# A change to a kernel

A Trainium2 kernel in Tile for eight cores. Each change is traced through the code before it is run; then its result is given, and at the end why.

## The inputs

From the reference program:

~~~python
D_MODEL = 1024
BATCH = 1
SEQ = 1024
DEPTH = 1
N_META = 16
BLOCK = 128
SB_HEADS = 8
SB_HEAD_DIM = 64
SB_WIDTH = SB_HEADS * SB_HEAD_DIM
HG_HEADS = 4
HG_EXPAND = 128
HG_HEAD_DIM = 128
HG_F_WIDTH = HG_HEADS * HG_EXPAND
HG_WIDTH = HG_HEADS * HG_HEAD_DIM
MIX_WIDTH = SB_WIDTH + HG_WIDTH
IN_WIDTH = 3 * SB_WIDTH + 2 * HG_F_WIDTH + 2 * HG_WIDTH
D_FF = -(-8 * D_MODEL // (3 * 256)) * 256
RMS_EPS = 1e-6
kernel_name = "hymba_stickbreak_hgrn2_hybrid"
_drawn_inputs = setup_float32
def setup_float32(seed: int = 0) -> dict:
    key = jax.random.key(0)
    ks = jax.random.split(key, 16)
    f32 = jnp.float32
    nrm = lambda k, shape, s: jax.random.normal(k, shape, f32) * s
    return {
        "x": nrm(ks[0], (BATCH, SEQ, D_MODEL), 1.0),
        "meta_tokens": nrm(ks[1], (N_META, D_MODEL), 1.0),
        "norm1_g": 1.0 + nrm(ks[2], (DEPTH, D_MODEL), 0.02),
        "w_in": nrm(ks[3], (DEPTH, D_MODEL, IN_WIDTH), D_MODEL ** -0.5),
        "sb_norm_g": 1.0 + nrm(ks[4], (DEPTH, SB_WIDTH), 0.02),
        "hg_norm_g": 1.0 + nrm(ks[5], (DEPTH, HG_WIDTH), 0.02),
        "hg_lb_logits": nrm(ks[6], (DEPTH + 1, HG_F_WIDTH), 0.5),
        "w_out": nrm(ks[7], (DEPTH, MIX_WIDTH, D_MODEL), MIX_WIDTH ** -0.5),
        "norm2_g": 1.0 + nrm(ks[8], (DEPTH, D_MODEL), 0.02),
        "w_gate": nrm(ks[9], (DEPTH, D_MODEL, D_FF), D_MODEL ** -0.5),
        "w_up": nrm(ks[10], (DEPTH, D_MODEL, D_FF), D_MODEL ** -0.5),
        "w_down": nrm(ks[11], (DEPTH, D_FF, D_MODEL), D_FF ** -0.5),
        "final_norm_g": 1.0 + nrm(ks[12], (D_MODEL,), 0.02),
    }
def setup_float32(seed=0):
    import zlib
    import numpy as np
    out = dict(_drawn_inputs(seed))
    spreads = {}
    factors = {'sb_norm_g': 4.888, 'hg_norm_g': 7.726, 'norm2_g': 4.975, 'final_norm_g': 2.889}
    for name, (base, spread) in spreads.items():
        noise = np.random.default_rng([zlib.crc32(name.encode()), seed]).standard_normal(out[name].shape)
        drawn = base * np.exp(spread * noise) if base else spread * noise
        out[name] = __import__('jax').numpy.asarray(drawn.astype(out[name].dtype))
    for name, factor in factors.items():
        out[name] = (out[name] * factor).astype(out[name].dtype)
    return out
def setup_inputs():
    return {k: jnp.asarray(v).astype(jnp.bfloat16) for k, v in setup_float32(0).items()}
~~~

## The kernel

This version passes the check below.

~~~python
from concourse import mybir
import concourse.bass as bass
from concourse.kernels.custom_comms.mesh import tile_mesh_alltoall_device, tile_mesh_allgather_device
AF = mybir.ActivationFunctionType
OP = mybir.AluOpType
AX = mybir.AxisListType
BF = mybir.dt.bfloat16
FP = mybir.dt.float32
U16 = mybir.dt.uint16
GROUPS = [list(range(8))]
EPS = 1e-6
NEG = -30000.0
DFF = 2816
NF = 22
LNEXP = "natural_log_exp_and_others"
def input_shard_spec():
    return {
        "hg_lb_logits": (None, ("core_a", "core_b")),
        "sb_norm_g": (None, ("core_a", "core_b", "hbm")),
        "hg_norm_g": (None, ("core_a", "core_b", "hbm")),
    }
def kernel(tc, ins, outs):
    nc = tc.nc
    V, S, P, T, Y = nc.vector, nc.scalar, nc.gpsimd, nc.tensor, nc.sync
    pid = Y.partition_id()
    x_d = ins["x"][0]
    w_in_d = ins["w_in"][0].rearrange("(k p) c -> p k c", p=128)
    w_out_d = ins["w_out"][0]
    w_gate_d = ins["w_gate"][0].rearrange("(k p) f -> p k f", p=128)
    w_up_d = ins["w_up"][0].rearrange("(k p) f -> p k f", p=128)
    w_down_d = ins["w_down"][0].rearrange("(k p) f -> p k f", p=128)
    main_cm = tc.sbuf_pool(name="main", bufs=1)
    main = main_cm.__enter__()
    ps_cm = tc.psum_pool(name="ps", bufs=1)
    ps = ps_cm.__enter__()
    p1_cm = tc.sbuf_pool(name="p1", bufs=1, side="right")
    p1 = p1_cm.__enter__()
    def mm_tile():
        return ps.tile([128, 512], FP, tag="mm", bufs=4, name="mm")
    def tp_tile():
        return ps.tile([128, 1024], BF, tag="tp", bufs=2, name="tp")
    S.preload_act_table_set(LNEXP)
    wg = main.tile([128, 8, DFF], BF, name="wg")
    xt = {}
    xp = {}
    def load_x(c):
        if c % 2 == 0:
            xp[c // 2] = main.tile([128, 2 if c < 8 else 1, 1024], BF, tag=f"x{c // 2}", bufs=1, name="xt")
        t = xp[c // 2][:, c % 2, :]
        if c == 0:
            P.memset(t[0:112, :], 0.0)
            Y.dma_start(out=t[112:128, :], in_=ins["meta_tokens"][:, :])
        else:
            Y.dma_start(out=t, in_=x_d[(c - 1) * 128 : c * 128, :])
        xt[c] = t
    wi = main.tile([128, 8, 576], BF, tag="wi", bufs=1, name="wi")
    W_F, W_HQ, W_QK, W_N = 0, 128, 256, 384
    g1 = main.tile([128, 8], BF, name="g1")
    for c in range(5):
        load_x(c)
    Y.dma_start(out=wi[:, :, 0:128], in_=w_in_d[:, :, bass.ds((pid // 2) * 128 + 2048, 128)])
    Y.dma_start(out=wi[:, :, 128:256], in_=w_in_d[:, :, bass.ds((pid // 2) * 128 + 1536, 128)])
    for i, base in enumerate((0, 512, 3072, 2560, 1024)):
        Y.dma_start(
            out=wi[:, :, 256 + 64 * i : 320 + 64 * i], in_=w_in_d[:, :, bass.ds(pid * 64 + base, 64)]
        )
    for c in range(5, 9):
        load_x(c)
    S.dma_start(out=g1[:], in_=ins["norm1_g"][0].rearrange("(k p) -> p k", p=128))
    lbl = main.tile([128, 2], BF, name="lbl")
    S.dma_start(out=lbl[:], in_=ins["hg_lb_logits"].rearrange("r p -> p r"))
    hgain = main.tile([128, 1], BF, name="hgain")
    Y.dma_start(out=hgain[0:64, :], in_=ins["hg_norm_g"].rearrange("o p -> p o"))
    Y.dma_start(out=hgain[64:128, :], in_=ins["sb_norm_g"].rearrange("o p -> p o"))
    g2 = main.tile([128, 8], BF, name="g2")
    Y.dma_start(out=g2[:], in_=ins["norm2_g"][0].rearrange("(k p) -> p k", p=128))
    gf = main.tile([128, 8], BF, name="gf")
    Y.dma_start(out=gf[:], in_=ins["final_norm_g"][:].rearrange("(k p) -> p k", p=128))
    xo = main.tile([128, 1024], BF, tag="rs", bufs=1, name="xo")
    Y.dma_start(out=xo[0:64, :], in_=x_d[bass.ds(pid * 64, 64), :])
    Y.dma_start(out=xo[64:128, :], in_=x_d[bass.ds(pid * 64 + 512, 64), :])
    wo = main.tile([128, 8, 1024], BF, name="wo")
    for q in range(2):
        sl = slice(512 * q, 512 * q + 512)
        Y.dma_start(out=wo[0:64, :, sl], in_=w_out_d[512:1024, sl].rearrange("(r p) d -> p r d", p=64))
        Y.dma_start(out=wo[64:128, :, sl], in_=w_out_d[0:512, sl].rearrange("(r p) d -> p r d", p=64))
    ident = main.tile([128, 128], BF, name="ident")
    P.memset(ident[:], 0.0)
    P.affine_select(out=ident[:], in_=ident[:], compare_op=OP.not_equal, fill=1.0, base=0, pattern=[[-1, 128]], channel_multiplier=1)
    zer = main.tile([128, 128], BF, name="zer")
    V.memset(zer[:], 0.0)
    epst = main.tile([128, 1], FP, name="epst")
    V.memset(epst[:], EPS)
    onesm = main.tile([128, 128], BF, name="onesm")
    V.memset(onesm[:], 1.0 / 1024)
    blk = main.tile([128, 128], BF, name="blk")
    V.memset(blk[:], 0.0)
    V.memset(blk[0:64, 0:64], 1.0 / 128)
    V.memset(blk[64:128, 64:128], 1.0 / 64)
    nones = main.tile([128, 128], BF, name="nones")
    V.memset(nones[:], -1.0)
    def warm(rhs, n):
        pw = mm_tile()
        for _ in range(n):
            T.matmul(pw[:], lhsT=zer[:], rhs=rhs, start=True, stop=True)
    warm(zer[:].unsqueeze(1).to_broadcast([128, 4, 128]), 12)
    lbd = main.tile([128, 8], FP, name="lbd")
    V.tensor_sub(lbd[:, 0:1], lbl[:, 0:1], lbl[:, 1:2])
    S.activation(lbd[:, 1:2], lbd[:, 0:1], AF.Exp, scale=-1.0)
    V.tensor_scalar(lbd[:, 1:2], lbd[:, 1:2], 1e18, None, op0=OP.min)
    V.tensor_scalar(lbd[:, 2:3], lbd[:, 1:2], 1.0, None, op0=OP.add)
    V.reciprocal(lbd[:, 3:4], lbd[:, 2:3])
    lb = lbd[:, 3:4]
    S.activation(lbd[:, 4:5], lbd[:, 2:3], AF.Ln)
    V.tensor_add(lbd[:, 5:6], lbd[:, 4:5], lbd[:, 0:1])
    V.tensor_scalar(lbd[:, 6:7], lbd[:, 5:6], -1.0, 0.0, op0=OP.mult, op1=OP.min)
    ln1mlb = lbd[:, 6:7]
    uT = main.tile([128, 8, 1152], BF, tag="uT", bufs=1, name="uT")
    ss1 = main.tile([128, 32], FP, name="ss1")
    def norm_tile(c):
        u = p1.tile([128, 1024], BF, tag="u", bufs=3, name="u")
        S.activation(wg[:, :, DFF - 128 : DFF], xt[c].rearrange("p (k t) -> p k t", k=8), AF.Square, accum_out=ss1[:, c : c + 1])
        S.activation(ss1[:, 10 + c : 11 + c], ss1[:, c : c + 1], AF.Ln, scale=1.0 / 1024, bias=epst[:])
        S.activation(ss1[:, 20 + c : 21 + c], ss1[:, 10 + c : 11 + c], AF.Exp, scale=-0.5)
        warm(xt[c][:, 0:512], 3)
        V.tensor_scalar(u[:], xt[c], ss1[:, 20 + c : 21 + c], None, op0=OP.mult)
        tp = tp_tile()
        for k in range(8):
            T.transpose(tp[:, k * 128 : (k + 1) * 128], u[:, k * 128 : (k + 1) * 128], ident[:])
        dst = uT[:, :, c * 128 : (c + 1) * 128]
        if c in (6, 8):
            S.copy(dst, tp[:].rearrange("p (k t) -> p k t", k=8))
        else:
            V.tensor_copy(dst, tp[:].rearrange("p (k t) -> p k t", k=8))
    def fold_w(eng, lo, hi):
        for k in range(8):
            eng.tensor_scalar(wi[:, k, lo:hi], wi[:, k, lo:hi], g1[:, k : k + 1], 1.0, op0=OP.mult, op1=OP.mult)
    QT = p1.tile([128, 1024], BF, name="QT")
    KT = p1.tile([128, 1152], BF, name="KT")
    vig = p1.tile([128, 9, 256], BF, name="vig")
    gateT = p1.tile([128, 1024], BF, name="gateT")
    KPs = [p1.tile([128, 4, 4, 128], BF, name=f"KP{h}") for h in range(2)]
    KPm = p1.tile([128, 128], BF, name="KPm")
    scTs = [p1.tile([128, 4, 128], BF, name=f"scT{h}") for h in range(2)]
    S32 = p1.tile([128, 64], FP, name="S32")
    Sb = p1.tile([128, 9, 128], BF, name="Sb")
    bcar = p1.tile([128, 1], FP, name="bcar")
    V.memset(KT[:], 0.0)
    V.memset(QT[64:128, :], 0.0)
    V.memset(vig[:, :, 128:192], 0.0)
    negm = main.tile([128, 128], BF, name="negm")
    ntri = main.tile([128, 128], BF, name="ntri")
    cmask = main.tile([128, 128], U16, name="cmask")
    def consts3():
        P.memset(negm[:], 0.0)
        P.affine_select(out=negm[:], in_=negm[:], compare_op=OP.is_gt, fill=NEG, base=0, pattern=[[1, 128]], channel_multiplier=-1)
        P.memset(ntri[:], 0.0)
        P.affine_select(out=ntri[:], in_=ntri[:], compare_op=OP.is_gt, fill=-1.0, base=0, pattern=[[1, 128]], channel_multiplier=-1)
        P.memset(cmask[:].bitcast(BF), 1.0)
        P.affine_select(out=cmask[:].bitcast(BF), in_=cmask[:].bitcast(BF), compare_op=OP.is_ge, fill=0.0, base=0, pattern=[[1, 128]], channel_multiplier=-1)
        P.memset(KPm[:], 0.0)
        P.memset(KPs[0][:], 0.0)
        P.memset(Sb[:, :, 64:128], 0.0)
        P.memset(scTs[0][:], 0.0)
        P.memset(KPs[1][:], 0.0)
        P.memset(scTs[1][:], 0.0)
        P.memset(gateT[64:128, :], 1.0)
        P.tensor_scalar(gateT[64:128, :], gateT[64:128, :], hgain[64:128, :], 1.0, op0=OP.mult, op1=OP.mult)
    def proj_T(wo_, t0, n, dst):
        for k in range(8):
            T.matmul(dst, lhsT=wi[:, k, wo_ : wo_ + 128], rhs=uT[:, k, t0 : t0 + n], start=(k == 0), stop=(k == 7))
    o_ps = {}
    def nat_tiles(cs):
        pn = mm_tile()
        for i, c in enumerate(cs):
            for k in range(8):
                T.matmul(pn[:, 256 * i : 256 * i + 192], lhsT=uT[:, k, c * 128 : (c + 1) * 128], rhs=wi[:, k, W_N : W_N + 192], start=(k == 0), stop=(k == 7))
        n = len(cs)
        pv = pn[:].rearrange("p (c w) -> p c w", c=2)
        V.tensor_copy(vig[:, cs[0] : cs[0] + n, 0:128], pv[:, 0:n, 0:128])
        S.copy(vig[:, cs[0] : cs[0] + n, 192:256], pv[:, 0:n, 128:192])
    H = [dict(), dict()]
    def hg_f(h):
        t0 = 128 + 512 * h
        lo = 0 if h == 0 else 16
        E = p1.tile([128, 528], FP, tag="E", bufs=2, name="E")
        L1 = p1.tile([128, 528], FP, tag="L1", bufs=1, name="L1")
        L2 = p1.tile([128, 528], FP, tag="L2", bufs=2, name="L2")
        if h == 0:
            pm = mm_tile()
            proj_T(W_F, 112, 16, pm[:, 0:16])
            S.activation(E[:, 0:16], pm[:, 0:16], AF.Exp, scale=-1.0)
        pf = mm_tile()
        proj_T(W_F, t0, 512, pf[:])
        S.activation(E[:, 16:528], pf[:], AF.Exp, scale=-1.0)
        V.tensor_scalar(E[:, lo:528], E[:, lo:528], 1e18, None, op0=OP.min)
        S.activation(L1[:, lo:528], E[:, lo:528], AF.Ln, scale=lb, bias=1.0)
        S.activation(L2[:, lo:528], E[:, lo:528], AF.Ln, bias=1.0)
        b = p1.tile([128, 528], FP, tag="b", bufs=1, name="b")
        if h == 0:
            V.tensor_tensor_scan(b[:], L1[:], L2[:], 0.0, op0=OP.add, op1=OP.subtract)
            V.tensor_copy(bcar[:], b[:, 527:528])
        else:
            V.tensor_copy(b[:, 15:16], bcar[:])
            V.tensor_tensor_scan(b[:, 16:528], L1[:, 16:528], L2[:, 16:528], bcar[:], op0=OP.add, op1=OP.subtract)
        H[h].update(E=E, L2=L2, b=b)
    def sb_qk(h):
        t0 = 128 + 512 * h
        if h == 0:
            pm2 = mm_tile()
            proj_T(W_QK, 112, 16, pm2[:, 0:16])
            V.tensor_copy(KT[0:64, 112:128], pm2[64:128, 0:16])
        pqk = mm_tile()
        proj_T(W_QK, t0, 512, pqk[:])
        S.activation(QT[0:64, 512 * h : 512 * h + 512], pqk[0:64, :], AF.Copy, scale=0.125)
        V.tensor_copy(KT[0:64, t0 : t0 + 512], pqk[64:128, :])
    def hg_e(h):
        t0 = 128 + 512 * h
        lo = 0 if h == 0 else 16
        E, L2, b = H[h]["E"], H[h]["L2"], H[h]["b"]
        d = p1.tile([128, 528], FP, tag="d", bufs=1, name="d")
        Qe = p1.tile([128, 512], FP, tag="Qe", bufs=1, name="Qe")
        b4 = b[:, 16:528].rearrange("p (n s) -> p n s", s=32)
        d4 = d[:, 16:528].rearrange("p (n s) -> p n s", s=32)
        V.tensor_tensor(d4, b4, b4[:, :, 15:16].to_broadcast([128, 16, 32]), op=OP.subtract)
        if h == 0:
            V.tensor_scalar(d[:, 0:16], b[:, 0:16], b[:, 15:16], None, op0=OP.subtract)
        V.tensor_scalar(d[:, lo:528], d[:, lo:528], 80.0, -80.0, op0=OP.min, op1=OP.max)
        bm = b4[:, :, 15]
        bm2 = bm.rearrange("p (c i) -> p c i", c=4)
        dec = p1.tile([128, 88], FP, tag="dec", bufs=2, name="dec")
        dec4 = dec[:, 0:64].rearrange("p (c i j) -> p c i j", c=4, i=4)
        V.tensor_tensor(
            dec4,
            bm2.unsqueeze(3).to_broadcast([128, 4, 4, 4]),
            bm2.unsqueeze(2).to_broadcast([128, 4, 4, 4]),
            op=OP.subtract,
        )
        bpv = b[:, 15:527].rearrange("p (c s) -> p c s", c=4)[:, :, 0:1]
        ben = b[:, 16:528].rearrange("p (c s) -> p c s", c=4)[:, :, 127:128]
        V.tensor_tensor(dec[:, 64:80].rearrange("p (c i) -> p c i", c=4), bm2, bpv.to_broadcast([128, 4, 4]), op=OP.subtract)
        V.tensor_tensor(dec[:, 80:84].unsqueeze(2), ben, bm2[:, :, 3:4], op=OP.subtract)
        V.tensor_tensor(dec[:, 84:88].unsqueeze(2), ben, bpv, op=OP.subtract)
        V.tensor_scalar(dec[:], dec[:], 0.0, None, op0=OP.min)
        V.tensor_tensor(L2[:, lo:528], L2[:, lo:528], d[:, lo:528], op=OP.add)
        H[h].update(d=d, dec=dec, dec4=dec4, Qe=Qe)
    def hg_e2(h):
        t0 = 128 + 512 * h
        lo = 0 if h == 0 else 16
        E, L2, d, dec, dec4, Qe = (H[h][k] for k in ("E", "L2", "d", "dec", "dec4", "Qe"))
        S.activation(dec[:], dec[:], AF.Exp)
        S.activation(Qe[:], d[:, 16:528], AF.Exp)
        S.activation(L2[:, lo:528], L2[:, lo:528], AF.Exp, scale=-1.0, bias=ln1mlb)
        pq = mm_tile()
        proj_T(W_HQ, t0, 512, pq[:])
        Qh = p1.tile([128, 512], BF, tag="Qh", bufs=2, name="Qh")
        Qx = p1.tile([128, 512], BF, tag="Qx", bufs=2, name="Qx")
        V.tensor_tensor(Qh[:], pq[:], Qe[:], op=OP.mult)
        V.tensor_tensor(
            Qx[:].rearrange("p (n s) -> p n s", s=32),
            Qh[:].rearrange("p (n s) -> p n s", s=32),
            dec[:, 64:80].unsqueeze(2).to_broadcast([128, 16, 32]),
            op=OP.mult,
        )
        Kh = p1.tile([128, 512], BF, tag="Kh", bufs=2, name="Kh")
        V.tensor_tensor(Kh[:], L2[:, 16:528], E[:, 16:528], op=OP.mult)
        if h == 0:
            V.tensor_tensor(KPm[:, 112:128], L2[:, 0:16], E[:, 0:16], op=OP.mult)
        KP = KPs[h]
        Kh4 = Kh[:].rearrange("p (c j s) -> p c j s", c=4, j=4)
        for i in (3, 0, 1, 2):
            V.tensor_tensor(
                KP[:, :, i, 0 : 32 * (i + 1)].rearrange("p c (j s) -> p c j s", s=32),
                Kh4[:, :, 0 : i + 1, :],
                dec4[:, :, i, 0 : i + 1].unsqueeze(3).to_broadcast([128, 4, i + 1, 32]),
                op=OP.mult,
            )
        H[h].update(KP=KP, Qh=Qh, Qx=Qx, dec=dec)
    def gates(h):
        tpg = tp_tile()
        for c in range(4):
            T.transpose(tpg[:, c * 128 : (c + 1) * 128], vig[:, 4 * h + 1 + c, 0:128], ident[:])
        gE = p1.tile([64, 512], FP, tag="Qe", bufs=1, name="gE")
        S.activation(gE[:], tpg[0:64, 0:512], AF.Exp, scale=-1.0)
        V.tensor_scalar(gE[:], gE[:], 1e18, None, op0=OP.min)
        S.activation(gE[:], gE[:], AF.Ln, bias=1.0)
        S.activation(gE[:], gE[:], AF.Exp, scale=-1.0)
        V.scalar_tensor_tensor(gateT[0:64, 512 * h : 512 * h + 512], tpg[0:64, 0:512], hgain[0:64, :], gE[:], op0=OP.mult, op1=OP.mult)
    def hg_mm(h):
        KP, Qh, Qx, dec = H[h]["KP"], H[h]["Qh"], H[h]["Qx"], H[h]["dec"]
        if h == 0:
            tpm = tp_tile()
            T.transpose(tpm[:, 0:128], KPm[:], ident[:])
            KNm = p1.tile([128, 128], BF, name="KNm")
            V.tensor_copy(KNm[:], tpm[:, 0:128])
            um = mm_tile()
            T.matmul(um[:, 0:64], lhsT=KNm[:], rhs=vig[:, 0, 64:128], start=True, stop=True)
            V.tensor_copy(S32[:], um[:, 0:64])
            V.tensor_copy(Sb[:, 0, 0:64], um[:, 0:64])
        tpk = tp_tile()
        for c in range(4):
            T.transpose(tpk[:, c * 128 : (c + 1) * 128], KP[:, c, 3, :], ident[:])
        KN = p1.tile([128, 512], BF, tag="KN", bufs=1, name="KN")
        V.tensor_copy(KN[:], tpk[:, 0:512])
        up = mm_tile()
        for c in range(4):
            T.matmul(up[:, c * 64 : c * 64 + 64], lhsT=KN[:, c * 128 : (c + 1) * 128], rhs=vig[:, 4 * h + 1 + c, 64:128], start=True, stop=True)
        U = p1.tile([128, 4, 64], FP, tag="U", bufs=1, name="U")
        V.tensor_tensor(U[:], up[:, 0:256].rearrange("p (c v) -> p c v", c=4), dec[:, 80:84].unsqueeze(2).to_broadcast([128, 4, 64]), op=OP.mult)
        for c in range(4):
            V.scalar_tensor_tensor(S32[:], S32[:], dec[:, 84 + c : 85 + c], U[:, c, :], op0=OP.mult, op1=OP.add)
            V.tensor_copy(Sb[:, 4 * h + c + 1, 0:64], S32[:])
        scp = mm_tile()
        for c in range(4):
            for i in range(4):
                o = c * 128 + 32 * i
                T.matmul(scp[:, o : o + 32], lhsT=KP[:, c, i, :], rhs=Qh[:, o : o + 32], start=True, stop=True)
        V.copy_predicated(scTs[h][:], cmask[:].unsqueeze(1).to_broadcast([128, 4, 128]), scp[:].rearrange("p (c t) -> p c t", c=4))
        op_ = ps.tile([128, 512], FP, tag="o", bufs=2, name="o")
        o_ps[h] = op_
        T.matmul(op_[:], lhsT=zer[:], rhs=zer[:].unsqueeze(1).to_broadcast([128, 4, 128]), start=True, stop=False, skip_group_check=True)
        for c in range(4):
            sl = slice(c * 128, (c + 1) * 128)
            T.matmul(op_[:, sl], lhsT=vig[:, 4 * h + 1 + c, 64:192], rhs=scTs[h][:, c, :], start=False, stop=False, skip_group_check=True)
            T.matmul(op_[:, sl], lhsT=Sb[:, 4 * h + c, :], rhs=Qx[:, sl], start=False, stop=False, skip_group_check=True)
    sp = {}
    def z_mm(h, j, z, n, stop):
        q0 = 512 - n
        T.matmul(z[:, 0:n], lhsT=KT[:, j * 128 : (j + 1) * 128], rhs=QT[:, 512 * h + q0 : 512 * h + 512], start=True, stop=(stop and j < 4 * h + 1), skip_group_check=True)
        if j >= 4 * h + 1:
            T.matmul(z[:, 0:128], lhsT=ident[:], rhs=negm[:], start=False, stop=stop, skip_group_check=True)
    def ncols(h, j):
        return 512 if j < 4 * h + 1 else 512 - 128 * (j - 4 * h - 1)
    def sb_sp(h):
        for j in range(4 * h + 4, -1, -1):
            n = ncols(h, j)
            z = mm_tile()
            z_mm(h, j, z, n, True)
            if h == 0:
                if j == 4:
                    spa = main.tile([128, 768], BF, tag="aT1", bufs=1, name="spa")
                    spb = main.tile([128, 1024], BF, tag="hT1", bufs=1, name="spb")
                o = {4: 0, 3: 128, 2: 384, 1: 0, 0: 512}[j]
                t = (spa if j >= 2 else spb)[:, o : o + n]
            else:
                t = p1.tile([128, n], BF, name=f"sp{h}_{j}")[:]
            S.activation(t, z[:, 0:n], AF.Softplus)
            sp[h, j] = t
    def sb_w(h):
        op_ = o_ps[h]
        R, m = None, 0
        for j in range(4 * h + 4, -1, -1):
            n = ncols(h, j)
            z = mm_tile()
            z_mm(h, j, z, n, False)
            t = sp[h, j]
            T.matmul(z[:, 0:n], lhsT=ntri[:], rhs=t, start=False, stop=R is None, skip_group_check=True)
            if R is not None:
                T.matmul(z[:, n - m : n], lhsT=nones[:], rhs=R[:, 0:m], start=False, stop=True, skip_group_check=True)
            if j >= 1:
                if R is None:
                    R = t
                else:
                    r = p1.tile([128, 512], BF, tag="R", bufs=3, name="R")
                    if n > m:
                        V.tensor_copy(r[:, 0 : n - m], t[:, 0 : n - m])
                    V.tensor_tensor(r[:, n - m : n], t[:, n - m : n], R[:, 0:m], op=OP.add)
                    R = r
                m = n
            w = p1.tile([128, 512], BF, tag="w", bufs=3, name="w")
            S.activation(w[:, 0:n], z[:, 0:n], AF.Exp)
            T.matmul(op_[:, 512 - n : 512], lhsT=vig[:, j, 128:256], rhs=w[:, 0:n], start=False, stop=(j == 0), skip_group_check=True)
    rxs = {}
    def sb_out(h):
        op_ = o_ps[h]
        pay = p1.tile([128, 8, 128], BF, tag="E", bufs=2, name="pay")
        sq = p1.tile([128, 512], BF, tag="sq", bufs=1, name="sq")
        S.activation(sq[:], op_[:], AF.Square)
        sm = mm_tile()
        T.matmul(sm[:], lhsT=blk[:], rhs=sq[:], start=True, stop=True)
        V.tensor_tensor(
            pay[:, :, 0:64], op_[:].rearrange("p (d t) -> p d t", d=8),
            gateT[:, 512 * h : 512 * h + 512].rearrange("p (d t) -> p d t", d=8), op=OP.mult,
        )
        V.tensor_copy(pay[:, :, 64:128], sm[:].rearrange("p (d t) -> p d t", d=8))
        rx = main.tile([128, 8, 128], BF, name=f"rx{h}")
        rxs[h] = rx
        tile_mesh_alltoall_device(tc, rx[:], pay[:], replica_groups=GROUPS)
    wu = {}
    def load_wg(f, n):
        Y.dma_start(out=wg[:, :, f * 128 : (f + n) * 128], in_=w_gate_d[:, :, f * 128 : (f + n) * 128])
    def wu_pair(f):
        if f < 8:
            t = main.tile([128, 8, 256], BF, tag=f"x{f // 2}", bufs=1, name="wu")[:]
        elif f < 16:
            if f == 8:
                wu["b"] = main.tile([128, 4, 8, 256], BF, tag="uT", bufs=1, name="wub")
            t = wu["b"][:, (f - 8) // 2]
        elif f < 20:
            if f == 16:
                wu["c"] = main.tile([128, 2, 8, 256], BF, tag="wi", bufs=1, name="wuc")
            t = wu["c"][:, (f - 16) // 2]
        else:
            t = main.tile([128, 8, 256], BF, name="wud")[:]
        Y.dma_start(out=t, in_=w_up_d[:, :, f * 128 : (f + 2) * 128])
        wu[f] = t[:, :, 0:128]
        wu[f + 1] = t[:, :, 128:256]
    mt = [dict(), dict()]
    xoT = main.tile([128, 8, 128], BF, name="xoT")
    def xo_transpose():
        tp = tp_tile()
        for k in range(8):
            T.transpose(tp[:, k * 128 : (k + 1) * 128], xo[:, k * 128 : (k + 1) * 128], ident[:])
        V.tensor_copy(xoT[:].rearrange("p k t -> p (k t)"), tp[:])
    def row_rstd(src, nm):
        sq = main.tile([128, 8, 64], BF, tag="sq2", bufs=1, name="sq2")
        S.activation(sq[:].rearrange("p b t -> p (b t)"), src, AF.Square)
        pm = mm_tile()
        for b in range(8):
            T.matmul(pm[:, 0:64], lhsT=onesm[:], rhs=sq[:, b, :], start=(b == 0), stop=(b == 7))
        rs = main.tile([128, 64], FP, tag="rsn", bufs=2, name="rsn")
        S.activation(rs[:], pm[:, 0:64], AF.Ln, bias=epst[:])
        S.activation(rs[:], rs[:], AF.Exp, scale=-0.5)
        return rs
    def mix(h):
        rx = rxs[h]
        rs = main.tile([128, 8, 64], FP, tag="rs", bufs=1, name="rs")
        m = rx[0:64].rearrange("p (h two) c -> p h two c", two=2)
        V.tensor_tensor(
            rs[0:64].rearrange("p (h two) c -> p h two c", two=2),
            m[:, :, 0:1, 64:128].to_broadcast([64, 4, 2, 64]),
            m[:, :, 1:2, 64:128].to_broadcast([64, 4, 2, 64]), op=OP.add,
        )
        S.activation(rs[64:128], rx[64:128, :, 64:128], AF.Ln, bias=epst[64:128, :])
        S.activation(rs[0:64], rs[0:64], AF.Ln, bias=epst[0:64, :])
        S.activation(rs[:], rs[:], AF.Exp, scale=-0.5)
        mixT = main.tile([128, 8, 64], BF, tag="mixT", bufs=1, name="mixT")
        V.tensor_tensor(mixT[:], rx[:, :, 0:64], rs[:], op=OP.mult)
        pm = mm_tile()
        for b in range(8):
            for r in range(8):
                T.matmul(pm[:, b * 64 : b * 64 + 64], lhsT=wo[:, r, b * 128 : (b + 1) * 128], rhs=mixT[:, r, :], start=(r == 0), stop=(r == 7))
        hT = main.tile([128, 8, 64], FP, tag=f"hT{h}", bufs=1, name="hT")
        V.tensor_tensor(hT[:], pm[:].rearrange("p (b t) -> p b t", b=8), xoT[:, :, 64 * h : 64 * h + 64], op=OP.add)
        rs2 = row_rstd(hT[:].rearrange("p b t -> p (b t)"), "n2")
        hg2 = main.tile([128, 8, 64], FP, tag="hg2", bufs=1, name="hg2")
        V.tensor_tensor(hg2[:], hT[:], g2[:].unsqueeze(2).to_broadcast([128, 8, 64]), op=OP.mult)
        u2T = main.tile([128, 8, 64], BF, name=f"u2T{h}")
        V.tensor_tensor(u2T[:], hg2[:], rs2[:].unsqueeze(1).to_broadcast([128, 8, 64]), op=OP.mult)
        aT = main.tile([128, NF, 64], BF, tag=f"aT{h}", bufs=1, name="aT")
        mt[h].update(hT=hT, u2T=u2T, aT=aT)
    def gate_up(h, f0, n):
        u2T, aT = mt[h]["u2T"], mt[h]["aT"]
        pg, pu = mm_tile(), mm_tile()
        for f in range(n):
            for k in range(8):
                T.matmul(pg[:, f * 64 : f * 64 + 64], lhsT=wg[:, k, (f0 + f) * 128 : (f0 + f + 1) * 128], rhs=u2T[:, k, :], start=(k == 0), stop=(k == 7))
        for f in range(n):
            for k in range(8):
                T.matmul(pu[:, f * 64 : f * 64 + 64], lhsT=wu[f0 + f][:, k, :], rhs=u2T[:, k, :], start=(k == 0), stop=(k == 7))
        sg = main.tile([128, 512], BF, tag="sg", bufs=2, name="sg")
        S.activation(sg[:, 0 : 64 * n], pg[:, 0 : 64 * n], AF.Silu)
        V.tensor_tensor(aT[:, f0 : f0 + n, :].rearrange("p f t -> p (f t)"), sg[:, 0 : 64 * n], pu[:, 0 : 64 * n], op=OP.mult)
    def down(h, late):
        aT, hT = mt[h]["aT"], mt[h]["hT"]
        yp = ps.tile([128, 512], FP, tag="o", bufs=2, name="yp")
        T.matmul(yp[:], lhsT=zer[:], rhs=zer[:].unsqueeze(1).to_broadcast([128, 4, 128]), start=True, stop=False, skip_group_check=True)
        for k in range(NF):
            for b in range(8):
                T.matmul(yp[:, b * 64 : b * 64 + 64], lhsT=wd[:, k, b * 128 : (b + 1) * 128], rhs=aT[:, k, :], start=False, stop=(k == NF - 1), skip_group_check=True)
        V.tensor_tensor(hT[:].rearrange("p b t -> p (b t)"), hT[:].rearrange("p b t -> p (b t)"), yp[:], op=OP.add)
    def final(h, late):
        hT = mt[h]["hT"]
        rs = row_rstd(hT[:].rearrange("p b t -> p (b t)"), "nf")
        hg = main.tile([128, 8, 64], FP, tag="hg2", bufs=1, name="hgf")
        V.tensor_tensor(hg[:], hT[:], gf[:].unsqueeze(2).to_broadcast([128, 8, 64]), op=OP.mult)
        yT = main.tile([128, 8, 64], BF, tag="yT", bufs=1, name="yT")
        V.tensor_tensor(yT[:], hg[:], rs[:].unsqueeze(1).to_broadcast([128, 8, 64]), op=OP.mult)
        tp = tp_tile()
        for b in range(8):
            T.transpose(tp[0:64, b * 128 : (b + 1) * 128], yT[:, b, :], ident[:])
        yo = late.tile([64, 1024], BF, name=f"yo{h}")
        S.copy(yo[:, 0:512], tp[0:64, 0:512])
        V.tensor_copy(yo[:, 512:1024], tp[0:64, 512:1024])
        ya = late.tile([64, 8, 1024], BF, tag="ya", bufs=1, name=f"ya{h}")
        tile_mesh_allgather_device(tc, ya[:], yo[:], "R P F -> S P R F", replica_groups=GROUPS)
        Y.dma_start(out=outs[0][0, 512 * h : 512 * h + 512, :].rearrange("(r p) d -> p r d", p=64), in_=ya[:])
    ACTE = {mybir.EngineType.Activation, mybir.EngineType.Pool}
    with tc.manual_schedule(engines=ACTE):
        norm_tile(0)
        norm_tile(1)
        fold_w(P, 0, 128)
        fold_w(V, 128, 256)
        for c in range(2, 5):
            norm_tile(c)
        fold_w(P, 256, 576)
        norm_tile(5)
        norm_tile(6)
        hg_f(0)
        sb_qk(0)
        hg_e(0)
        norm_tile(7)
        norm_tile(8)
        consts3()
        hg_e2(0)
        nat_tiles([0])
        nat_tiles([1, 2])
        nat_tiles([3, 4])
        hg_f(1)
        sb_qk(1)
        hg_e(1)
        gates(0)
        nat_tiles([5, 6])
        nat_tiles([7, 8])
        for f in range(0, NF, 2):
            load_wg(f, 2)
            if f < 8:
                wu_pair(f)
        for f in range(8, NF, 2):
            wu_pair(f)
        sb_sp(0)
        sb_sp(1)
        hg_mm(0)
        S.preload_act_table_set(LNEXP)
        hg_e2(1)
        sb_w(0)
        sb_out(0)
        gates(1)
        hg_mm(1)
        sb_w(1)
        sb_out(1)
        xo_transpose()
        p1_cm.__exit__(None, None, None)
        late_cm = tc.sbuf_pool(name="late", bufs=1, side="right", reuse_waits="tile")
        late = late_cm.__enter__()
        wd = late.tile([128, NF, 1024], BF, name="wd")
        for k in range(0, NF, 2):
            Y.dma_start(out=wd[:, k : k + 2, :], in_=w_down_d[:, k : k + 2, :])
        mix(0)
        gate_up(0, 0, 8)
        S.preload_act_table_set(LNEXP)
        mix(1)
        gate_up(0, 8, 8)
        gate_up(0, 16, 6)
        gate_up(1, 0, 8)
        gate_up(1, 8, 8)
        gate_up(1, 16, 6)
        S.preload_act_table_set(LNEXP)
        down(0, late)
        final(0, late)
        down(1, late)
        final(1, late)
    late_cm.__exit__(None, None, None)
    ps_cm.__exit__(None, None, None)
    main_cm.__exit__(None, None, None)
~~~

## The check

Each version is built for the chip and then run in the instruction-level simulator with its race detector on. The run must end, and the outputs must be finite and agree with the reference within bounds. A version can fail by a data race, a semaphore race, a deadlock, NaN or inf, wrong values, a read of memory that it has not written, or a refusal by the build. The simulator fills memory that was never written with NaN and refuses most reads of bytes that still belong to an earlier tile. Tile gives a tile its slot at its first write; tiles of one tag take their slots in the order in which the code first writes them, while other ready work may be reordered; a deadlock over slots is found when the kernel is built.

## Change 1, to the kernel above

~~~diff
--- before.py
+++ after.py
@@ -38,9 +38,11 @@
     def mm_tile():
         return ps.tile([128, 512], FP, tag="mm", bufs=4, name="mm")
     def tp_tile():
-        return ps.tile([128, 1024], BF, tag="tp", bufs=2, name="tp")
+        return ps.tile([128, 1024], BF, tag="mm", bufs=4, name="tp")
     S.preload_act_table_set(LNEXP)
     wg = main.tile([128, 8, DFF], BF, name="wg")
+    def ff_tile():
+        return ps.tile([128, 512], FP, tag="ff", bufs=2, name="ff")
     xt = {}
     xp = {}
     def load_x(c):
@@ -119,19 +121,23 @@
     ss1 = main.tile([128, 32], FP, name="ss1")
     def norm_tile(c):
         u = p1.tile([128, 1024], BF, tag="u", bufs=3, name="u")
-        S.activation(wg[:, :, DFF - 128 : DFF], xt[c].rearrange("p (k t) -> p k t", k=8), AF.Square, accum_out=ss1[:, c : c + 1])
+        junk = wg[:, :, DFF - 128 : DFF]
+        if c in (1, 3):
+            junk = wg[:, :, DFF - 256 : DFF - 128]
+            xc = xt[c].rearrange("p (k t) -> p k t", k=8)
+            V.scalar_tensor_tensor(junk, xc, 1.0, xc, op0=OP.mult, op1=OP.mult, accum_out=ss1[:, c : c + 1])
+        else:
+            S.activation(junk, xt[c].rearrange("p (k t) -> p k t", k=8), AF.Square, accum_out=ss1[:, c : c + 1])
         S.activation(ss1[:, 10 + c : 11 + c], ss1[:, c : c + 1], AF.Ln, scale=1.0 / 1024, bias=epst[:])
         S.activation(ss1[:, 20 + c : 21 + c], ss1[:, 10 + c : 11 + c], AF.Exp, scale=-0.5)
-        warm(xt[c][:, 0:512], 3)
+        if c < 5:
+            warm(xt[c][:, 0:512], 2)
         V.tensor_scalar(u[:], xt[c], ss1[:, 20 + c : 21 + c], None, op0=OP.mult)
         tp = tp_tile()
         for k in range(8):
             T.transpose(tp[:, k * 128 : (k + 1) * 128], u[:, k * 128 : (k + 1) * 128], ident[:])
         dst = uT[:, :, c * 128 : (c + 1) * 128]
-        if c in (6, 8):
-            S.copy(dst, tp[:].rearrange("p (k t) -> p k t", k=8))
-        else:
-            V.tensor_copy(dst, tp[:].rearrange("p (k t) -> p k t", k=8))
+        V.tensor_copy(dst, tp[:].rearrange("p (k t) -> p k t", k=8))
     def fold_w(eng, lo, hi):
         for k in range(8):
             eng.tensor_scalar(wi[:, k, lo:hi], wi[:, k, lo:hi], g1[:, k : k + 1], 1.0, op0=OP.mult, op1=OP.mult)
@@ -177,7 +183,7 @@
                 T.matmul(pn[:, 256 * i : 256 * i + 192], lhsT=uT[:, k, c * 128 : (c + 1) * 128], rhs=wi[:, k, W_N : W_N + 192], start=(k == 0), stop=(k == 7))
         n = len(cs)
         pv = pn[:].rearrange("p (c w) -> p c w", c=2)
-        V.tensor_copy(vig[:, cs[0] : cs[0] + n, 0:128], pv[:, 0:n, 0:128])
+        S.copy(vig[:, cs[0] : cs[0] + n, 0:128], pv[:, 0:n, 0:128])
         S.copy(vig[:, cs[0] : cs[0] + n, 192:256], pv[:, 0:n, 128:192])
     H = [dict(), dict()]
     def hg_f(h):
@@ -204,6 +210,11 @@
             V.tensor_copy(b[:, 15:16], bcar[:])
             V.tensor_tensor_scan(b[:, 16:528], L1[:, 16:528], L2[:, 16:528], bcar[:], op0=OP.add, op1=OP.subtract)
         H[h].update(E=E, L2=L2, b=b)
+    def hg_q(h):
+        t0 = 128 + 512 * h
+        pq = ps.tile([128, 512], FP, tag="ff", bufs=2, name="pq")
+        proj_T(W_HQ, t0, 512, pq[:])
+        H[h]["pq"] = pq
     def sb_qk(h):
         t0 = 128 + 512 * h
         if h == 0:
@@ -251,12 +262,11 @@
         S.activation(dec[:], dec[:], AF.Exp)
         S.activation(Qe[:], d[:, 16:528], AF.Exp)
         S.activation(L2[:, lo:528], L2[:, lo:528], AF.Exp, scale=-1.0, bias=ln1mlb)
-        pq = mm_tile()
-        proj_T(W_HQ, t0, 512, pq[:])
+        pq = H[h]["pq"]
         Qh = p1.tile([128, 512], BF, tag="Qh", bufs=2, name="Qh")
         Qx = p1.tile([128, 512], BF, tag="Qx", bufs=2, name="Qx")
         V.tensor_tensor(Qh[:], pq[:], Qe[:], op=OP.mult)
-        V.tensor_tensor(
+        P.tensor_tensor(
             Qx[:].rearrange("p (n s) -> p n s", s=32),
             Qh[:].rearrange("p (n s) -> p n s", s=32),
             dec[:, 64:80].unsqueeze(2).to_broadcast([128, 16, 32]),
@@ -346,7 +356,7 @@
                 t = p1.tile([128, n], BF, name=f"sp{h}_{j}")[:]
             S.activation(t, z[:, 0:n], AF.Softplus)
             sp[h, j] = t
-    def sb_w(h):
+    def sb_w(h, at=-1, fn=None):
         op_ = o_ps[h]
         R, m = None, 0
         for j in range(4 * h + 4, -1, -1):
@@ -367,6 +377,8 @@
                     V.tensor_tensor(r[:, n - m : n], t[:, n - m : n], R[:, 0:m], op=OP.add)
                     R = r
                 m = n
+            if j == at:
+                fn()
             w = p1.tile([128, 512], BF, tag="w", bufs=3, name="w")
             S.activation(w[:, 0:n], z[:, 0:n], AF.Exp)
             T.matmul(op_[:, 512 - n : 512], lhsT=vig[:, j, 128:256], rhs=w[:, 0:n], start=False, stop=(j == 0), skip_group_check=True)
@@ -387,8 +399,24 @@
         rxs[h] = rx
         tile_mesh_alltoall_device(tc, rx[:], pay[:], replica_groups=GROUPS)
     wu = {}
+    pace = main.tile([1, 64], BF, name="pace")
+    sent = []
+    def paced(dst, src):
+        if len(sent) >= 2:
+            i = len(sent) % 64
+            prev = sent[-2]
+            Y.dma_start(out=pace[0:1, i : i + 1], in_=prev)
+        Y.dma_start(out=dst, in_=src)
+        d = dst
+        while len(d.shape) > 2:
+            d = d[:, 0]
+        sent.append(d[0:1, 0:1])
     def load_wg(f, n):
-        Y.dma_start(out=wg[:, :, f * 128 : (f + n) * 128], in_=w_gate_d[:, :, f * 128 : (f + n) * 128])
+        paced(wg[:, :, f * 128 : (f + n) * 128], w_gate_d[:, :, f * 128 : (f + n) * 128])
+    def stream_weights():
+        for f in range(0, NF, 2):
+            load_wg(f, 2)
+            wu_pair(f)
     def wu_pair(f):
         if f < 8:
             t = main.tile([128, 8, 256], BF, tag=f"x{f // 2}", bufs=1, name="wu")[:]
@@ -402,7 +430,7 @@
             t = wu["c"][:, (f - 16) // 2]
         else:
             t = main.tile([128, 8, 256], BF, name="wud")[:]
-        Y.dma_start(out=t, in_=w_up_d[:, :, f * 128 : (f + 2) * 128])
+        paced(t, w_up_d[:, :, f * 128 : (f + 2) * 128])
         wu[f] = t[:, :, 0:128]
         wu[f + 1] = t[:, :, 128:256]
     mt = [dict(), dict()]
@@ -422,7 +450,7 @@
         S.activation(rs[:], pm[:, 0:64], AF.Ln, bias=epst[:])
         S.activation(rs[:], rs[:], AF.Exp, scale=-0.5)
         return rs
-    def mix(h):
+    def mix_a(h):
         rx = rxs[h]
         rs = main.tile([128, 8, 64], FP, tag="rs", bufs=1, name="rs")
         m = rx[0:64].rearrange("p (h two) c -> p h two c", two=2)
@@ -436,10 +464,13 @@
         S.activation(rs[:], rs[:], AF.Exp, scale=-0.5)
         mixT = main.tile([128, 8, 64], BF, tag="mixT", bufs=1, name="mixT")
         V.tensor_tensor(mixT[:], rx[:, :, 0:64], rs[:], op=OP.mult)
-        pm = mm_tile()
+        pm = ff_tile()
         for b in range(8):
             for r in range(8):
                 T.matmul(pm[:, b * 64 : b * 64 + 64], lhsT=wo[:, r, b * 128 : (b + 1) * 128], rhs=mixT[:, r, :], start=(r == 0), stop=(r == 7))
+        mt[h]["pm"] = pm
+    def mix_b(h):
+        pm = mt[h]["pm"]
         hT = main.tile([128, 8, 64], FP, tag=f"hT{h}", bufs=1, name="hT")
         V.tensor_tensor(hT[:], pm[:].rearrange("p (b t) -> p b t", b=8), xoT[:, :, 64 * h : 64 * h + 64], op=OP.add)
         rs2 = row_rstd(hT[:].rearrange("p b t -> p (b t)"), "n2")
@@ -449,9 +480,9 @@
         V.tensor_tensor(u2T[:], hg2[:], rs2[:].unsqueeze(1).to_broadcast([128, 8, 64]), op=OP.mult)
         aT = main.tile([128, NF, 64], BF, tag=f"aT{h}", bufs=1, name="aT")
         mt[h].update(hT=hT, u2T=u2T, aT=aT)
-    def gate_up(h, f0, n):
+    def gate_up(h, f0, n, bank):
         u2T, aT = mt[h]["u2T"], mt[h]["aT"]
-        pg, pu = mm_tile(), mm_tile()
+        pg, pu = bank(), bank()
         for f in range(n):
             for k in range(8):
                 T.matmul(pg[:, f * 64 : f * 64 + 64], lhsT=wg[:, k, (f0 + f) * 128 : (f0 + f + 1) * 128], rhs=u2T[:, k, :], start=(k == 0), stop=(k == 7))
@@ -482,69 +513,66 @@
         yo = late.tile([64, 1024], BF, name=f"yo{h}")
         S.copy(yo[:, 0:512], tp[0:64, 0:512])
         V.tensor_copy(yo[:, 512:1024], tp[0:64, 512:1024])
-        ya = late.tile([64, 8, 1024], BF, tag="ya", bufs=1, name=f"ya{h}")
+        ya = late.tile([64, 8, 1024], BF, name="ya0") if h == 0 else main.tile([64, 8, 1024], BF, tag="uT", bufs=1, name="ya1")
         tile_mesh_allgather_device(tc, ya[:], yo[:], "R P F -> S P R F", replica_groups=GROUPS)
         Y.dma_start(out=outs[0][0, 512 * h : 512 * h + 512, :].rearrange("(r p) d -> p r d", p=64), in_=ya[:])
-    ACTE = {mybir.EngineType.Activation, mybir.EngineType.Pool}
+    ACTE = {mybir.EngineType.Activation, mybir.EngineType.Pool, mybir.EngineType.SP}
     with tc.manual_schedule(engines=ACTE):
         norm_tile(0)
         norm_tile(1)
-        fold_w(P, 0, 128)
-        fold_w(V, 128, 256)
+        fold_w(V, 0, 128)
         for c in range(2, 5):
             norm_tile(c)
-        fold_w(P, 256, 576)
+        fold_w(V, 128, 576)
+        hg_f(0)
+        sb_qk(0)
+        hg_q(0)
         norm_tile(5)
         norm_tile(6)
-        hg_f(0)
-        sb_qk(0)
         hg_e(0)
         norm_tile(7)
         norm_tile(8)
-        consts3()
         hg_e2(0)
         nat_tiles([0])
         nat_tiles([1, 2])
         nat_tiles([3, 4])
+        sb_sp(0)
+        S.preload_act_table_set(LNEXP)
+        gates(0)
+        hg_mm(0)
+        sb_w(0)
+        sb_out(0)
         hg_f(1)
         sb_qk(1)
+        hg_q(1)
         hg_e(1)
-        gates(0)
         nat_tiles([5, 6])
         nat_tiles([7, 8])
-        for f in range(0, NF, 2):
-            load_wg(f, 2)
-            if f < 8:
-                wu_pair(f)
-        for f in range(8, NF, 2):
-            wu_pair(f)
-        sb_sp(0)
+        xo_transpose()
+        stream_weights()
         sb_sp(1)
-        hg_mm(0)
         S.preload_act_table_set(LNEXP)
         hg_e2(1)
-        sb_w(0)
-        sb_out(0)
+        mix_a(0)
         gates(1)
         hg_mm(1)
-        sb_w(1)
+        sb_w(1, 3, lambda: mix_b(0))
         sb_out(1)
-        xo_transpose()
+        gate_up(0, 0, 8, ff_tile)
         p1_cm.__exit__(None, None, None)
         late_cm = tc.sbuf_pool(name="late", bufs=1, side="right", reuse_waits="tile")
         late = late_cm.__enter__()
         wd = late.tile([128, NF, 1024], BF, name="wd")
         for k in range(0, NF, 2):
-            Y.dma_start(out=wd[:, k : k + 2, :], in_=w_down_d[:, k : k + 2, :])
-        mix(0)
-        gate_up(0, 0, 8)
+            paced(wd[:, k : k + 2, :], w_down_d[:, k : k + 2, :])
         S.preload_act_table_set(LNEXP)
-        mix(1)
-        gate_up(0, 8, 8)
-        gate_up(0, 16, 6)
-        gate_up(1, 0, 8)
-        gate_up(1, 8, 8)
-        gate_up(1, 16, 6)
+        mix_a(1)
+        mix_b(1)
+        gate_up(0, 8, 8, mm_tile)
+        gate_up(0, 16, 6, ff_tile)
+        gate_up(1, 0, 8, mm_tile)
+        gate_up(1, 8, 8, ff_tile)
+        gate_up(1, 16, 6, mm_tile)
         S.preload_act_table_set(LNEXP)
         down(0, late)
         final(0, late)
~~~

### Trace

1. The diff in order.
 - `tp_tile` moves to tag "mm" (4 bufs); new `ff_tile`, tag "ff", 2 bufs.
 - `norm_tile`: c = 1, 3 square on V into `wg[:, :, DFF-256:DFF-128]`; `warm` runs 2 matmuls and only for c < 5; all uT copies go to V.
 - `nat_tiles`: first copy moves to S.
 - New `hg_q` puts `pq` in "ff"; `hg_e2` picks it up; Qx goes to P.
 - `sb_w` gains `at`, `fn`.
 - `paced`, `pace`, `sent`, `stream_weights` pace the weight DMAs.
 - `mix` splits into `mix_a` and `mix_b`, with pm in "ff"; `gate_up` takes `bank`.
 - `ya1` goes to the main tag "uT".
 - Schedule: SP joins ACTE; folds all on V; halves reordered; `consts3()` goes from after `norm_tile(8)`; `mix_b(0)` runs inside `sb_w(1)` at j = 3; `gate_up(0, 0, 8)` precedes the p1 exit.

2. PSUM banks. Before: mm 4 + tp 2 + o 2 = 8. After: mm 4 + ff 2 + o 2 = 8. `tp` is [128, 1024] BF = 2048 bytes per partition, and `mm` is 512 x 4 = 2048 bytes, so one slot of the tag is one bank either way. The Trainium skill gives 8 banks of 2 KiB per partition. The total fits exactly.

3. Rotation of "ff". First writes in code order: pq0, pq1, pm0, then pg and pu of `gate_up(0, 0, 8)`, then pm1, and the later pairs. pq1 takes the second slot; pm0 reuses pq0's, whose last reader is the Qh product in `hg_e2(0)`, earlier in the code. The pg of `gate_up(0, 0, 8)` reuses pq1's, read in `hg_e2(1)` before `mix_a(0)`. pu reuses pm0's, read by `mix_b(0)` inside `sb_w(1)`, also earlier. pm1 then needs pg's slot, released by the Silu of the first `gate_up`. No wait points forward.

4. `norm_tile` on V. `V.scalar_tensor_tensor(junk, xc, 1.0, xc, ...)` has both SBUF inputs at partition 0 and an accumulator output to `ss1[:, c:c+1]`, which S then reads through a tracked dependency. c = 0 is still squared on S, after the memset of rows 0:112 and the meta DMA. The junk columns of wg are overwritten later by `load_wg`, tracked as write after write. Closed.

5. Qx on P. Operands are Qx, Qh (BF) and `dec[:, 64:80]` (FP), all SBUF; the skill's ban on GpSimd is for PSUM. Qh is a V product in SBUF, `pq` itself stays on V. Legal.

6. Pacing. First trip: `len(sent)` = 0, then 1, so no pace DMA; the third call reads `sent[-2]`, the first wg piece. A wg slice [128, 8, 256] has three dims, one `d[:, 0]` makes [128, 256], then `[0:1, 0:1]`. wu pieces and wd pieces [128, 2, 1024] reduce the same way. Total calls 11 + 11 + 11 = 33, so `pace` columns never repeat. The read bytes were written by the earlier DMA. Last wd trip reads wd's own piece. Does a pace read touch a tile already replaced? The tiles behind x0..x3, uT and wi have one wu user each; "uT" gets `ya1` only in `final(1)`, after all pacing. Closed.

7. Shared SBUF tags. "rs": xo, then rs of `mix_a(0)`; `xo_transpose()` now precedes `mix_a(0)`, so xo is released. "Qe": Qe0, gE0, Qe1, gE1 in order; Qe0 is read in `hg_e2(0)` before `gates(0)`. "E": E0, pay0, E1, pay1 over two slots; E1 takes E0's slot after `hg_e2(0)`, and pay1 takes pay0's after the first alltoall. "aT1" and "hT1" hold spa and spb, last read in `sb_w(0)`, long before `mix_b(1)`. No cycle shows here.

8. The removed call. What did `consts3()` write? `P.memset(negm[:], 0.0)` and its affine_select, ntri, cmask, `KPm[:]`, `KPs[0][:]`, `KPs[1][:]`, `Sb[:, :, 64:128]`, both scTs, and `gateT[64:128, :]`. Question: does the new version call it elsewhere, or does another line write these bytes? Among the added lines of the schedule, between `norm_tile(0)` and `final(1, late)`, no `consts3()` occurs, and no added line writes negm, ntri or cmask. The definition stays, without a caller. The setup lines that remain, `V.memset(KT[:], 0.0)`, `V.memset(QT[64:128, :], 0.0)` and `V.memset(vig[:, :, 128:192], 0.0)`, cover other tiles.

9. First reads. `hg_e2(0)` only writes `KPm[:, 112:128]` and the lower blocks of KP. Then `sb_sp(0)`, first trip j = 4: n = 512 - 128*(4-1) = 128, and `j >= 4 * h + 1` holds, so `T.matmul(z[:, 0:128], lhsT=ident[:], rhs=negm[:], ...)` reads all of negm. No write of negm exists anywhere in the program. The same happens at j = 3, 2, 1; j = 0 skips the mask.

10. Later reads of the same kind. `hg_mm(0)` transposes `KPm[:]`, columns 0:112 of which have no writer; the score matmul for i = 0 reads `KP[:, c, 0, :]` with columns 32:128 unwritten; `copy_predicated` uses cmask unwritten; `Sb[:, 4*h+c, :]` reads columns 64:128; `sb_w(0)` reads ntri; `sb_out` reads `gateT[64:128]`. All of these come later: `sb_sp(0)` comes first in the code order.

11. Which name the failure takes. The bytes of negm are not merely stale; they have no writer, and a tile is given its slot at its first write, so this tile never has one. That is likely reported as a read of memory never written. If it were allowed to flow, NaN would enter z and the Softplus, which would be the later symptom.

12. Weighing. Banks, slot order, pacing and the new P operand close. The forecast is a failure by reading unwritten memory, with NaN as the less likely label.

Verdict before the run: it reads memory that it has not written, or goes out of bounds (chance of passing: 2 in 100).

### Result

The version was refused by the build.

~~~text
ValueError: Not enough space for pool "p1" with 69.40625 kb per partition, max_allocated=0 in MemoryType.SB. There was 69.375 kb per partition left
Pool allocated at kernel.py:44
~~~

## Trying a fix

The build asks 69.40625 kb per partition for pool "p1" and has 69.375 kb left: 32 bytes short. The p1 tiles still sum to 71072 bytes, as before the change. What grew is main: `pace = main.tile([1, 64], BF, name="pace")` reserves 128 bytes on every partition, though it has one row, so the space left fell from 69.5 kb. A repair must return at least 32 bytes while every pace DMA keeps its own column. There are 33 paced calls, so 31 pace DMAs, at indices 2 to 32; modulo 32 they stay distinct. Shrinking `pace` leaves every compute buffer alone. Separately, steps 8 to 10 found that `consts3()` lost its call, leaving negm, ntri, cmask and the padding unwritten; it must run before `hg_e2(0)`.

~~~diff
--- before.py
+++ after.py
@@ -400,9 +400,9 @@
         tile_mesh_alltoall_device(tc, rx[:], pay[:], replica_groups=GROUPS)
     wu = {}
-    pace = main.tile([1, 64], BF, name="pace")
+    pace = main.tile([1, 32], BF, name="pace")
     sent = []
     def paced(dst, src):
         if len(sent) >= 2:
-            i = len(sent) % 64
+            i = len(sent) % 32
             prev = sent[-2]
             Y.dma_start(out=pace[0:1, i : i + 1], in_=prev)
@@ -533,4 +533,5 @@
         norm_tile(7)
         norm_tile(8)
+        consts3()
         hg_e2(0)
         nat_tiles([0])
~~~

`pace` now takes 64 bytes, so 69.4375 kb is left against 69.40625 kb, a margin of 32 bytes. The 31 indices run 2 to 31 and then 0, with no repeat. The restored call writes all constants before their first readers and adds no tile. The remaining risk is a fault hidden by the allocation error: slot order under the shared "mm" tag, the SP order, or `ya1` in the "uT" slot. Those orders recount without a forward wait. Chance of passing: 82 in 100.

The patched version passed the check.

The pass confirms that the two `pace` edits and the call fit and run, not that each was needed; the patched version was not run on a chip. It cures the shortage, keeps the pacing and gives up nothing. Fewer buffers for `R` would also free space. That a repair "must" let "every pace DMA" keep "its own column" is false: `pace` is never read, and Tile orders two writes of one column.

## Why change 1 failed

An SBUF tile takes its row's bytes, rounded up to 32, on all 128 partitions, however few rows it has, and pools that are open together must fit in what one partition has. The printed shapes and the message give this. Before the change 96 bytes were spare, and `pace` takes 128; moving `ya1` costs nothing, since its 16384 bytes lie in a "uT" slot of 18432.

On a chip. The build refuses this version, so no program exists and nothing reaches a chip.

The trace in hindsight. No step added up SBUF. Step 2 totals PSUM only, and step 6 examines the pacing, columns and lifetimes of `pace` without its bytes, as if a one-row tile were free. The printed tiles of p1 and `main` come to 212864 bytes together, against the roughly 208 KiB (212992) usable in the Trainium skill's SBUF page: close enough to demand a byte count. The message implies 160 bytes more in use or reserved than these lines account for.

Steps 8 to 10 found a real omission: `consts3()` has no caller. The patched version has the call again, after `norm_tile(8)`. The reads that steps 9 and 10 list are as they say. Step 12 is wrong to forecast them as the failure: pool space is settled while building, before any read. What the missing call would do in a run was not tried.

To carry over. When a change adds even a one-row tile to a long-lived SBUF pool beside a nearly full one, add up all pools that are open together in bytes per partition first, counting every tag at its largest tile, rounded up to 32 bytes, times its buffers. Rank a shortage of space ahead of any fault at run time.
